# A change to a kernel

A Trainium2 kernel in raw Bass. Each change is traced through the code before it is run; then its result is given, and at the end why.

## The inputs

From the reference program:

~~~python
D_MODEL = 1024
BATCH = 1
SEQ = 512
DEPTH = 1
MEM_LEN = 256
D_MIX = D_MODEL
DN_HEAD_DIM = 128
DN_HEADS = (D_MIX // 2) // DN_HEAD_DIM
D_DN = DN_HEADS * DN_HEAD_DIM
D_RG = D_MIX - D_DN
RG_BLOCKS = 4
RG_BLOCK_W = D_RG // RG_BLOCKS
RG_C = 8.0
CONV_WIDTH = 4
CHUNK = 64
XA_HEADS = 4
XA_HEAD_DIM = D_MODEL // XA_HEADS
N_EXPERTS = 32
TOP_K = 4
D_FF = D_MODEL
SWIGLU_LIMIT = 7.0
SWIGLU_ALPHA = 1.702
MOE_BLOCK = 128
EPS = 1e-6
kernel_name = "hybrid_deltanet_rglru_memxattn_moe"
~~~

The reference program's inputs, by name, type and shape:

~~~text
x: float32 [1, 512, 1024]
mem: float32 [1, 256, 1024]
norm_mix: float32 [1, 1024]
w_in: float32 [1, 1024, 3080]
dn_conv: float32 [1, 4, 1536]
dn_a_log: float32 [1, 4]
dn_dt_bias: float32 [1, 4]
dn_norm: float32 [1, 128]
rg_conv: float32 [1, 4, 512]
rg_conv_b: float32 [1, 512]
rg_w_a: float32 [1, 4, 128, 128]
rg_b_a: float32 [1, 4, 128]
rg_w_x: float32 [1, 4, 128, 128]
rg_b_x: float32 [1, 4, 128]
rg_lambda: float32 [1, 512]
w_out: float32 [1, 1024, 1024]
norm_cross: float32 [1, 1024]
norm_mem: float32 [1, 1024]
w_cq: float32 [1, 1024, 1024]
w_ckv: float32 [1, 1024, 2048]
w_co: float32 [1, 1024, 1024]
norm_moe: float32 [1, 1024]
w_router: float32 [1, 1024, 32]
b_router: float32 [1, 32]
w_gate: float32 [1, 32, 1024, 1024]
b_gate: float32 [1, 32, 1024]
w_up: float32 [1, 32, 1024, 1024]
b_up: float32 [1, 32, 1024]
w_down: float32 [1, 32, 1024, 1024]
b_down: float32 [1, 32, 1024]
norm_final: float32 [1024]
~~~

## The kernel

This version passes the check below. Parts that the changes do not touch are left out, as marked.

~~~python
import math
from contextlib import ExitStack
import concourse.bass as bass
from concourse import mybir
ALU = mybir.AluOpType
ACT = mybir.ActivationFunctionType
AX_X = mybir.AxisListType.X
F32 = mybir.dt.float32
BF16 = mybir.dt.bfloat16
F32R = mybir.dt.float32r
I32 = mybir.dt.int32
U32 = mybir.dt.uint32
# ... lines 13 to 15 left out
def build_layer(nc, x, mem, norm_mix, w_in, dn_conv, dn_a_log, dn_dt_bias, dn_norm, rg_conv, rg_conv_b,
# ... lines 17 to 22 left out
    HALF = KT // 2
# ... lines 24 to 49 left out
    with ExitStack() as ctx:
# ... lines 51 to 54 left out
        ps = ctx.enter_context(nc.psum_tensor("ps", [P, 8, 512], F32))
        def quarters(bank):
            return ps[:, bank, :].rearrange("p (c f) -> p c f", c=4)
# ... lines 58 to 61 left out
        xs_t, hs_t = (sb(n, [P, 4, P]) for n in ("xs_t", "hs_t"))
# ... lines 63 to 68 left out
        ident = sb("ident", [P, P])
# ... lines 70 to 181 left out
        ba_done, ba_ready, g_ready, gp_done, gp_ready = sem("ba_done"), sem("ba_ready"), sem("g_ready"), sem("gp_done"), sem("gp_ready")
# ... lines 183 to 210 left out
        hst_done, HST_DONE, hst_ready, HST_READY = gp_done, 1, ba_done, 2
# ... lines 212 to 218 left out
        down_done, y_ready, rows_there = sem("down_done"), sem("y_ready"), sem("rows_there")
# ... lines 220 to 385 left out
        def _(pool):
# ... lines 387 to 392 left out
            link(pool.memset(ident[:], 0.0))
            pool.affine_select(out=ident[:], in_=ident[:], compare_op=ALU.not_equal, fill=1.0, base=0,
# ... lines 395 to 539 left out
            def block_rows_out(b):
                pool.wait_ge(y_ready, at(b, 2, 2))
# ... lines 542 to 618 left out
        def _(act):
# ... lines 620 to 638 left out
            def norm_rows(src, s, waits=()):
# ... lines 640 to 646 left out
                act.activation(xn[:, s % 2], src, ACT.Copy, scale=rstd[:, s:s + 1]).then_inc(xn_ready, 1)
            def piece_hi(f):
# ... lines 649 to 654 left out
                act.activation(parts_of(f, 0), piece(f), ACT.Copy).then_inc(wfh_ready, 1)
            def normed_hi(s, src):
                t = (s if s < NT else s - MT) % NT
                act.wait_ge(tr_evac, 2 * (s + 1))
                act.activation(act_hi[:, :, t * P:(t + 1) * P], src[:, :, t * P:(t + 1) * P], ACT.Copy).then_inc(ah_ready, 1)
# ... lines 660 to 676 left out
            def tap(j, r, nj, bias):
# ... lines 678 to 680 left out
                if bias is None:
                    act.activation(chan[:, j], ps[:, j % 6], ACT.Copy, scale=w3).then_inc(tap_ready, 1)
# ... lines 683 to 692 left out
            def sums_of(j):
                act.wait_ge(l2_done, j + 1)
                act.activation(chan[:, 16 + j], ps[:, 6 + j % 2], ACT.Copy).then_inc(l2_evac, 1)
            for j in range(24):
# ... lines 697 to 731 left out
                if j == 1:
                    act.wait_ge(bias_split, 1)
                    act.activation(b_hi, b_f, ACT.Copy).then_inc(bias_split, 1)
# ... lines 735 to 764 left out
            def rg_hi(n):
                act.wait_ge(rg_done, n + 1)
                act.activation(act_hi[:, n], chan[:, 20 + n], ACT.Copy).then_inc(ah_ready, 1)
            for h in range(H):
                act.wait_ge(x1t_done, h + 1)
                act.activation(y_m[:, h], ps[:, X1_BANK[h]], ACT.Copy).then_inc(y1_ready, 1)
            for i in range(24):
# ... lines 772 to 776 left out
                act.activation(q_m[:, i % 2], ps[:, 3 * (i % 2)], ACT.Copy).then_inc(qm_ready, 1)
                if 2 <= i < 22:
                    act.wait_ge(x1t_done, H + i - 1)
                    act.activation(x_m[:, (i - 2) % 4], ps[:, 3 * (i % 2) + 2], ACT.Copy).then_inc(x_lev, 1)
# ... lines 781 to 791 left out
            for h in range(H):
                act.wait_ge(wt_done, h + 1)
                act.activation(chan[:, 4 + h], ps[:, 6 + h % 2], ACT.Copy, scale=-1.0).then_inc(wt_ready, 1)
            for c in range(NT):
                for h in range(H):
# ... lines 797 to 799 left out
                    act.activation(vnew[:, h * P:(h + 1) * P], ps[:, h % 2, 0:P], ACT.Copy).then_inc(vn_ready, 1)
# ... lines 801 to 811 left out
            for h in range(H):
# ... lines 813 to 815 left out
                act.activation(act_hi[:, (6, 7, 4, 5)[h]], chan[:, 12 + h], ACT.Copy).then_inc(ah_ready, 1)
# ... lines 817 to 824 left out
            for m in range(MT):
                ms = slice(m * P, (m + 1) * P)
                act.wait_ge(tr_evac, 2 * (NT + m + 1))
                act.activation(mem_hi[:, :, ms], mem_t[:, :, ms], ACT.Copy).then_inc(ah_ready, 1)
# ... lines 829 to 832 left out
            def v_copy(i):
                act.wait_ge(mk_mm, 9 + i)
                act.activation(extra[:, 4 + i // 2 + 2 * (i % 2)], ps[:, i], ACT.Copy).then_inc(mk_evac, 1)
            piece_hi(F_CK)
            piece_hi(F_CK + 1)
            for i in range(KT):
                act.wait_ge(mk_mm, i + 1)
                act.activation(extra[:, 0:4, :].rearrange("p a t -> p (a t)")[:, i * M:(i + 1) * M], ps[:, i % 4, 0:M], ACT.Copy).then_inc(mk_evac, 1)
# ... lines 841 to 858 left out
            def query_copy(i):
                act.wait_ge(*used(F_CQ + i))
                act.activation(chan[:, i], ps[:, i % 2], ACT.Copy).then_inc(q_evac, 1)
# ... lines 862 to 872 left out
            def prob_copies(h):
                for m in range(MT):
                    act.wait_ge(pt_mm, 2 * h + m + 1)
                    act.activation(chan[:, 8 + 2 * h + m], ps[:, 4 + m], ACT.Copy).then_inc(pt_evac, 1)
            def value_hi(h):
                for i in (2 * h, 2 * h + 1):
                    act.wait_ge(o_mm, i + 1)
                    act.activation(act_hi[:, i], ps[:, 6 + i % 2], ACT.Copy).then_inc(ah_ready, 1)
# ... lines 881 to 915 left out
                link(act.activation(sq_scr[:, 512:D], resid[:, t, 512:D], ACT.Square, accum_out=ss[:, s:s + 1]))
                act.activation(rms[:, s:s + 1], ss[:, s:s + 1], ACT.Sqrt, scale=1.0 / D, bias=rms[:, s:s + 1]).then_inc(stat_ready, 1)
            def scaled_h2(t):
                s = 2 * NT + MT + t
                act.wait_ge(rows_ready, t + 1)
                act.wait_ge(rstd_ready, s + 1)
                act.activation(row_buf[t], row_buf[t], ACT.Copy, scale=rstd[:, s:s + 1]).then_inc(xn_ready, 1)
            def hi(c, block=None):
                m = (GM + c // KT) % 3
                k = c % KT
                if c % KT == 0:
                    slot = 2 * m
                    act.wait_ge(w_in_slot[slot], base[m] + 16 if block is None else at(block, 32, base[m] + 16))
                act.activation(split_w(c, 0), ring[:, m, k], ACT.Copy).then_inc(hi_ready, 1)
            def hi_free(c, n):
                act.wait_ge(split_used, at(n, SPLIT, c - NSPLIT + 1))
            for c in range(3, N_CO):
                if c < N_CO - 2:
                    piece_hi(F_CO + c + 2)
                if c in (8, 10):
                    norm_h2(c // 2 - 4)
                if c in (11, 13):
                    scaled_h2((c - 11) // 2)
            half_h2(2)
            half_h2(3)
            hi(0)
            hi(1)
            rest_h2(2)
            rest_h2(3)
            scaled_h2(2)
            scaled_h2(3)
            act.wait_ge(co_mm, 8)
            hi(2)
            hi(3)
            act.wait_ge(top_ready, NT + 1)
            act.activation(gates[:], gates[:], ACT.Exp).then_inc(gexp_ready, 1)
            act.wait_ge(lg_mm, NT)
            hi(4)
            hi(5)
            xt = ps[:, 6:8, :].rearrange("p b f -> p (b f)")
            for i in range(2):
                act.wait_ge(hn_out[i], 16 * (NT // 2))
            act.wait_ge(x0_mm, 1)
            act.activation(x_hi[:, 0:512], xt[:, 0:512], ACT.Copy).then_inc(x0_hi, 1)
            act.wait_ge(xgt_done, 1)
            act.activation(x_hi[:, 512:D], xt[:, 512:D], ACT.Copy).then_inc(xhi_ready, 1)
            act.wait_ge(codes_ready, 1)
            n_pairs = act.value_load(nblocks[0:1, 0:1], min_val=MIN_PAIRS, max_val=SLOTS - 1)
            def expert_hi(b):
                for c in range(NSPLIT, 13):
                    hi_free(c, b)
                    hi(c, b)
                act.wait_ge(split_used, at(b, SPLIT, KT))
                act.activation(gs, ps[:, 0:2, :].rearrange("p b f -> p (b f)"), ACT.Sigmoid, scale=1.702).then_inc(sg_ready, 1)
                for c in range(13, 22):
                    hi_free(c, b)
                    hi(c, b)
                for i in range(2):
                    act.wait_ge(hidt_done, at(b, 2, i + 1))
                    act.activation(hid_hi[:, i * 512:(i + 1) * 512], ps[:, 2 + i], ACT.Copy).then_inc(hidhi_ready, 1)
                act.wait_ge(xs_done, b[0] + (XS + 1))
                act.activation(xs_t[:], quarters(6), ACT.Copy).then_inc(xs_ready, 1)
                for c in range(22, SPLIT):
                    hi_free(c, b)
                    hi(c, b)
            def next_x_hi(b):
                act.wait_ge(xgt_done, at(b, 1, 2))
                act.activation(x_hi[:], xt, ACT.Copy).then_inc(xhi_ready, 1)
            def scaled_rows(b):
                act.wait_ge(gate_in, at(b, 16, 16))
                for i in range(2):
                    act.wait_ge(*((down_done, at(b, 1, 1)) if i == 0 else (split_used, at(b, SPLIT, SPLIT))))
                    act.activation(y_sb[:, i * 512:(i + 1) * 512], ps[:, 4 + i], ACT.Copy, scale=gate_sb[:]).then_inc(y_ready, 1)
            def next_hi(c, b):
                hi_free(SPLIT + c, b)
                if c == 0:
                    act.wait_ge(w_in_slot[2 * GM], at(b, 32, base[GM] + 48))
                act.activation(split_w(c, 0), ring[:, GM, c], ACT.Copy).then_inc(hi_ready, 1)
            def half_gate(n):
                act.wait_ge(s_used, n * 3 + (S_USED + 1))
# ... lines 996 to 1002 stand in the diff
                act.activation(y_s[:], ps[:, 4], ACT.Copy, scale=gate_s).then_inc(ys_ready, 1)
            with act.Fori(0, n_pairs) as n:
                expert_hi((n, 0))
                scaled_rows((n, 0))
                half_gate(n)
                half_hidden(n)
                next_x_hi((n, 0))
                for c in range(NSPLIT):
                    if c == NSPLIT - 1:
                        half_scaled(n)
                    next_hi(c, (n, 0))
            expert_hi((n_pairs, 0))
            scaled_rows((n_pairs, 0))
            act.wait_ge(gain_in, 16 * 4)
            act.wait_ge(split_used, at((n_pairs, 0), SPLIT, SPLIT - NSPLIT + 1))
            act.activation(bd_parts[0:3 * E], bd_rows[0:3 * E], ACT.Copy).then_inc(bias_split, 1)
            half_gate(n_pairs)
            act.wait_ge(xgt_done, n_pairs + 2)
            act.activation(g_stack, ps[0:3 * E, 6, :], ACT.Copy).then_inc(xhi_ready, 1)
            half_hidden(n_pairs)
            half_scaled(n_pairs)
            for t in range(NT):
                act.wait_ge(sum_ready, SUM + t + 1)
                if t >= 1:
                    act.wait_ge(stat_ready, 14 + t)
                link(act.activation(up, resid_end[:, t], ACT.Square, accum_out=ss[:, t:t + 1]))
                act.activation(rms[:, t:t + 1], ss[:, t:t + 1], ACT.Sqrt, scale=1.0 / D, bias=eps_t).then_inc(stat_ready, 1)
        @block.tensor
        def _(pe):
            def transposes(s, first=None):
                pe.wait_ge(xn_ready, s + 1)
                for b in range(2):
                    bank = (2 * (s % 2) + 4 if first is None else first) + b
                    if first is not None:
                        pe.wait_ge(h1_ready, 4)
                    else:
                        pe.wait_ge(tr_evac, 2 * (s - 2) + b + 1)
                    for k in range(4):
                        last = pe.transpose(quarters(bank)[:, k], xn[:, s % 2, (4 * b + k) * P:(4 * b + k + 1) * P], ident[:])
                    last.then_inc(tr_done, 1)
            def fill_wait(n, bank):
                for _ in range(n):
                    pe.matmul(ps[:, bank, 0:2 * P], sel[:, 0], sel[:, :, :].rearrange("p j f -> p (j f)"), start=True, stop=True)
            pe.wait_ge(sel_ready, 1)
            fill_wait(40, 1)
            pe.wait_ge(consts_ready, 3)
            for t in range(NT):
                pe.wait_ge(resid_in[t], 16)
                pe.wait_ge(xn_ready, t + 1)
                for b in range(2):
                    bank = 2 * (t % 2) + 4 + b
                    if t >= 2:
                        pe.wait_ge(tr_evac, 2 * (t - 2) + b + 1)
                    for k in range(4):
                        last = pe.matmul(quarters(bank)[:, k], resid[:, t, (4 * b + k) * P:(4 * b + k + 1) * P], diag[:, t], start=True, stop=True)
                    last.then_inc(tr_done, 1)
                if t == 0:
                    pe.wait_ge(par_in, 16 * 11)
                    pe.transpose(ps[:, 0, 0:P], par_rows[:], ident[:]).then_inc(par_t, 1)
            pe.wait_ge(par_ready, 1)
            pe.wait_ge(tr_evac, 2 * NT)
            pe.wait_ge(ba_in, 16)
            for k in range(KT):
                last = pe.matmul(ps[0:2 * H, 7], w_ba[:, k], chan[:, k], start=(k == 0), stop=(k == KT - 1))
            last.then_inc(ba_done, 1)
            def ba_tokens():
                pe.wait_ge(ba_ready, 1)
                for t in range(NT):
                    last = pe.transpose(ps[:, 7, 8 * t:8 * t + 8], ba_t[:, t * P:(t + 1) * P], ident[0:2 * H, 0:2 * H])
                last.then_inc(ba_done, 1)
            def by_channels(f, o, a_hi=act_hi, a_lo=act_lo):
                for k in range(KT):
                    for w, a in ((0, a_hi), (1, a_hi), (0, a_lo)):
                        last = pe.matmul(o, parts_of(f, w)[:, k], a[:, k], start=(k == 0 and w == 0 and a is a_hi),
                                         stop=(k == KT - 1 and a is a_lo))
                return last
            for j in range(24):
                pe.wait_ge(al_ready, NT)
                pe.wait_ge(wfl_ready, j + 1)
                if j >= 6:
# ... lines 1083 to 1108 left out
            def head_products(h):
                for w in range(4):
                    if h > 0:
                        pe.wait_ge(kk_evac, 4 * (h - 1) + w + 1)
                    for c in range(4):
                        kc = chan[:, 4 + h, c * P:(c + 1) * P]
                        o = quarters(4 + w)[:, c]
# ... lines 1116 to 1119 left out
                        elif w == 2:
                            last = pe.transpose(o, kc, ident[:])
                        else:
                            last = pe.transpose(o, chan[:, 8 + h, c * P:(c + 1) * P], ident[:])
                    last.then_inc(kk_done, 1)
            def first_inverse(h):
                pe.wait_ge(x1_ready, h + 1)
                for c in range(4):
                    last = pe.transpose(quarters(X1_BANK[h])[:, c], quart(x_m[:, h])[:, c], ident[:])
# ... lines 1129 to 1148 left out
            def level_q(i):
# ... lines 1150 to 1155 left out
                for c in range(4):
                    last = pe.matmul(quarters(3 * (i % 2))[:, c], quart(as_m[:, i % 2])[:, c], quart(y_m[:, h])[:, c], start=True, stop=True)
                last.then_inc(qm_done, 1)
            def level_p(i):
# ... lines 1160 to 1165 left out
                for c in range(4):
                    qc, xc = quart(q_m[:, i % 2])[:, c], quart(x_m[:, h])[:, c]
                    last = pe.matmul(quarters(3 * (i % 2) + 1)[:, c], xc, qc, start=True, stop=True)
                last.then_inc(p_done, 1)
            def level_t(i):
# ... lines 1171 to 1173 left out
                for c in range(4):
                    last = pe.transpose(quarters(3 * (i % 2) + 2)[:, c], quart(y_m[:, i % 4])[:, c], ident[:])
# ... lines 1176 to 1183 left out
            for h in range(H):
# ... lines 1185 to 1187 left out
                for c in range(4):
                    last = pe.matmul(quarters(6 + h % 2)[:, c], quart(chan[:, 4 + h])[:, c], quart(y_m[:, h])[:, c], start=True, stop=True)
# ... lines 1190 to 1192 left out
            for c in range(NT):
# ... lines 1194 to 1204 left out
                for h in range(H):
# ... lines 1206 to 1208 left out
                    o = quarters(4 + h)[:, c]
# ... lines 1210 to 1288 left out
            def prob_transposes(h):
                pe.wait_ge(p_ready, h + 1)
                pr = xn[:, h % 2].rearrange("p (t m) -> p t m", t=NT)
                for m in range(MT):
                    if h >= 1:
                        pe.wait_ge(pt_evac, 2 * (h - 1) + m + 1)
                    for t in range(NT):
                        last = pe.transpose(quarters(4 + m)[:, t], pr[:, t, m * P:(m + 1) * P], ident[:])
# ... lines 1297 to 1334 left out
            def h2_transposes(t, b, bank, count):
                pe.wait_ge(h2_ready, (2 if t < 2 else 6) + t % 2 + 1 if b == 1 else (4 if t < 2 else 5 + t % 2))
                pe.wait_ge(tr_evac, 2 * (2 * NT + MT) + count)
                for k in range(4):
                    last = pe.transpose(quarters(bank)[:, k], resid[:, t, (4 * b + k) * P:(4 * b + k + 1) * P], ident[:])
# ... lines 1340 to 1381 left out
            for b in range(2):
                for k in range(4):
                    for t in range(NT):
                        rk = row_buf[t][:, (4 * b + k) * P:(4 * b + k + 1) * P]
                        last = pe.matmul(quarters(6 + b)[:, k], rk, oh_first[:, t], start=(t == 0), stop=(t == NT - 1))
                last.then_inc(x0_mm if b == 0 else xgt_done, 1)
            def gathered_transposes(halves=(0, 1)):
                for b in halves:
                    for k in range(4):
                        last = pe.transpose(quarters(6 + b)[:, k], xg[:, (4 * b + k) * P:(4 * b + k + 1) * P], ident[:])
                if b == 1:
                    last.then_inc(xgt_done, 1)
# ... lines 1394 to 1399 left out
            pe.wait_ge(tab_step, 2)
            pe.matmul(ps[0:1, 4, 0:2 * SLOTS], extra[:, 7, 484:485], ident[:, 0:2 * SLOTS], start=True, stop=True).then_inc(tab_mm, 1)
            pe.wait_ge(codes_ready, 1)
            n_pairs = pe.value_load(nblocks[0:1, 0:1], min_val=MIN_PAIRS, max_val=SLOTS - 1)
            UP_BIAS = 4
            def bias_rows(j):
                for i in range(2):
                    last = pe.matmul(ps[:, 2 * j + i], sel[:, j], bias4[:, i * 512:(i + 1) * 512], start=True, stop=False)
                return last
            pe.wait_ge(bias4_in, 16)
            bias_rows(0)
            def expert(b):
                def tile(bank, c, i, a, last_k):
                    for part, (w, xp) in enumerate(((0, a[0]), (1, a[0]), (0, a[1]))):
                        o = pe.matmul(ps[:, bank + i], xp[:, c % KT * P:(c % KT + 1) * P], split_w(c, w)[:, i * 512:(i + 1) * 512],
                                      start=False, stop=(last_k and part == 2))
                    return o
                x_parts = (x_hi, x_lo)
                pe.wait_ge(xlo_ready, at(b, 1, 1))
                for j in range(2):
                    for k in range(KT if j == 0 else KT - 3):
                        c = KT * j + k
                        pe.wait_ge(lo_ready, at(b, SPLIT, c + 1))
                        if c == UP_BIAS:
                            bias_rows(1).then_inc(bias4_used, 1)
                        for xp, part in ((x_hi, 0), (x_hi, 1), (x_lo, 0)):
                            for i in range(2):
                                last = pe.matmul(ps[:, 2 * j + i], xp[:, k * P:(k + 1) * P], split_w(c, part)[:, i * 512:(i + 1) * 512],
                                                 start=False, stop=(k == KT - 1 and xp is x_lo))
                        last.then_inc(split_used, 1)
                for i in range(2):
                    for c in range(GU - 3, GU):
                        if i == 0:
                            pe.wait_ge(lo_ready, at(b, SPLIT, c + 1))
                        last = tile(2, c, i, x_parts, c == GU - 1)
                        if i == 1:
                            last.then_inc(split_used, 1)
                    if i == 0:
                        last.then_inc(up_half, 1)
                pe.wait_ge(xs_in, b[0] * 16 + 16)
                for k in range(4):
                    last = pe.transpose(quarters(6)[:, k], xg_s[:, k * P:(k + 1) * P], ident[:])
                last.then_inc(xs_done, 1)
                hk = hid.rearrange("t (h p k) -> t h k p", h=2, k=HALF)
                for h in range(2):
                    pe.wait_ge(hid_ready, at(b, 2, h + 1))
                    for k in range(4):
                        last = pe.transpose(quarters(2 + h)[:, k], hk[:, h, k], ident[:])
                    last.then_inc(hidt_done, 1)
                    if h == 0:
                        pe.wait_ge(bias_s_in, b[0] * 16 + 16)
                        for j in range(2):
                            last = pe.matmul(ps[:, j], sel_s[:, j], bias_s[:], start=True, stop=False)
                        last.then_inc(s_front, 1)
                pe.wait_ge(ys_ready, b[0] + YS)
                for k in range(KT):
                    c = GU + k
                    pe.wait_ge(lo_ready, at(b, SPLIT, c + 1))
                    if k % HALF == 0:
                        pe.wait_ge(hidhi_ready, at(b, 2, k // HALF + 1))
                    for xp, part in ((hid_hi, 0), (hid_hi, 1), (hid_lo, 0)):
                        if xp is hid_lo and k % HALF == 0:
                            pe.wait_ge(hidlo_ready, at(b, 2, k // HALF + 1))
                        for i in range(2):
                            last = pe.matmul(ps[:, 4 + i], xp[:, k * P:(k + 1) * P], split_w(c, part)[:, i * 512:(i + 1) * 512],
                                             start=(k == 0 and xp is hid_hi and part == 0), stop=(k == KT - 1 and xp is hid_lo))
                            if k == KT - 1 and xp is hid_lo and i == 0:
                                last.then_inc(down_done, 1)
                    last.then_inc(split_used, 1)
            def half_block(n, last_block=False):
                def columns(bank, j, x):
                    pe.wait_ge(w_in_slot[2 * ((GM + j) % 3)], n * 32 + (base[(GM + j) % 3] + 32))
                    for c in range(KT):
                        for i in range(2):
                            last = pe.matmul(ps[i * HP:(i + 1) * HP, bank], x[:, c % HALF, c // HALF * HP:(c // HALF + 1) * HP],
                                             ring[:, (GM + j) % 3, c, i * 512:(i + 1) * 512], start=(j == 2 and c == 0), stop=(c == KT - 1))
                    last.then_inc(s_used, 1)
                pe.wait_ge(xs_ready, n + (XS + 1))
                columns(0, 0, xs_t)
                columns(1, 1, xs_t)
# ... lines 1480 to 1485 stand in the diff
                        last = pe.transpose(ps[0:3 * E, 6, t * P:(t + 1) * P], g_parts[:, t], ident[:])
                    last.then_inc(xgt_done, 1)
# ... lines 1488 to 1502 stand in the diff
                    for t in range(2):
# ... lines 1504 to 1510 stand in the diff
            def last_bias(t, i):
                pe.matmul(ps[:, LAST_BANKS[t][i]], g_stack[:, t * P:(t + 1) * P], bd_parts[0:3 * E, i * 512:(i + 1) * 512], start=True, stop=False)
            pe.wait_ge(sel_s_ready, SEL_S)
            with pe.Fori(0, n_pairs) as n:
                expert((n, 0))
                half_block(n)
            expert((n_pairs, 0))
            half_block(n_pairs, last_block=True)
            pe.wait_ge(iota_ready, 3)
            pe.wait_ge(ys_ready, n_pairs + (YS + 1))
            for t in range(NT):
                if t == 3:
                    last_bias(3, 0)
                for i in range(2):
                    last = pe.matmul(ps[:, LAST_BANKS[t][i]], last_oh[i * HP:(i + 1) * HP, t * P:(t + 1) * P], y_s[i * HP:(i + 1) * HP, :],
                                     start=False, stop=True)
                last.then_inc(sum_mm, 1)
        @block.vector
        def _(dve):
            chain = [0]
            def link(ins):
                chain[0] += 1
                ins.then_inc(dve_c, 1)
                dve.wait_ge(dve_c, chain[0])
            dve.memset(par_rows[:], 0.0).then_inc(par_clear, 1)
            dve.memset(eps_t, EPS).then_inc(par_clear, 1)
            def recip_rms(s):
                dve.wait_ge(stat_ready, s + 1)
                dve.reciprocal(rstd[:, s:s + 1], rms[:, s:s + 1]).then_inc(rstd_ready, 1)
            def evac_t(s, gain, dst, first=None):
                for b in range(2):
                    dve.wait_ge(tr_done, 2 * s + b + 1)
                    g = par[:, gain + 4 * b:gain + 4 * b + 4].unsqueeze(2).to_broadcast([P, 4, P])
                    bank = (2 * (s % 2) + 4 if first is None else first) + b
                    dve.tensor_tensor(dst(b), quarters(bank), g, ALU.mult).then_inc(tr_evac, 1)
            dve.wait_ge(consts_ready, 3)
            dve.tensor_copy(sel[:], extra[:, 7, 0:2 * P].rearrange("p (j f) -> p j f", j=2)).then_inc(sel_ready, 1)
            def piece_lo(f):
                dve.wait_ge(wfh_ready, f + 1)
                dve.tensor_tensor(parts_of(f, 1), piece(f), parts_of(f, 0), ALU.subtract).then_inc(wfl_ready, 1)
            def normed_lo(t, count, src):
                dve.wait_ge(ah_ready, count)
                ts = slice(t * P, (t + 1) * P)
                dve.tensor_tensor(act_lo[:, :, ts], src[:, :, ts], act_hi[:, :, ts], ALU.subtract).then_inc(al_ready, 1)
            for t in range(NT + 2):
                if t < NT:
                    recip_rms(t)
                    dve.wait_ge(rstd_ready, t + 1)
                    dve.tensor_scalar(diag[:, t], ident[:], rstd[:, t:t + 1], None, ALU.mult).then_inc(xn_ready, 1)
                if t == 1:
                    dve.wait_ge(par_t, 1)
                    dve.tensor_copy(par[:], ps[:, 0, 0:P]).then_inc(par_ready, 1)
                    dve.wait_ge(par_ready, 1)
                if t >= 2:
                    evac_t(t - 2, R_MIX, lambda b: chan[:, 4 * b:4 * b + 4, (t - 2) * P:(t - 1) * P])
            for t in (1, 3):
                normed_lo(t, t + 1, chan[:, 0:8])
            piece_lo(0)
            piece_lo(1)
            dve.wait_ge(ba_done, 1)
            dve.tensor_copy(ba_t, ps[0:2 * H, 7]).then_inc(ba_ready, 1)
            bt = ps[:, 7, 0:32].rearrange("p (c w) -> p w c", c=4)
            v3 = lambda a: a.rearrange("p (h c) -> p h c", h=4)
            def gates_of_ba():
                dve.wait_ge(ba_done, 2)
                dve.wait_ge(small_in, 16 * 4)
                dve.tensor_copy(v3(beta), bt[:, 0:4])
                dve.tensor_tensor(v3(sp_in[:, 0:16]), bt[:, 4:8], dtb.unsqueeze(2).to_broadcast([P, 4, 4]), ALU.add)
                link(dve.tensor_scalar(sp_in[:, 16:20], par[:, R_LAM:R_LAM + 4], -1.0, None, ALU.mult))
                dve.scalar_tensor_tensor(out=sp_s, in0=sp_in, scalar=-1.0, in1=sp_in, op0=ALU.mult, op1=ALU.max).then_inc(sp_ready, 1)
                dve.wait_ge(exp_small, 1)
                link(dve.tensor_scalar(sp_s, sp_e, 2.0, None, ALU.add))
                link(dve.reciprocal(sp_s, sp_s))
                link(dve.tensor_tensor(sp_s, sp_s, sp_e, ALU.mult))
                link(dve.tensor_tensor(sp_s2, sp_s, sp_s, ALU.mult))
                link(dve.tensor_scalar(sp_e, sp_s2, 1.0 / 17, None, ALU.mult))
                for d in (15, 13, 11, 9, 7, 5, 3):
                    link(dve.scalar_tensor_tensor(out=sp_e, in0=sp_e, scalar=1.0 / d, in1=sp_s2, op0=ALU.add, op1=ALU.mult))
                link(dve.scalar_tensor_tensor(out=sp_e, in0=sp_e, scalar=1.0, in1=sp_s, op0=ALU.add, op1=ALU.mult))
                link(dve.tensor_scalar(sp_e, sp_e, 2.0, None, ALU.mult))
# ... lines 1591 to 1636 left out
            for h in range(H):
# ... lines 1638 to 1640 left out
                link(dve.tensor_tensor(quart(a_m[:, h]), quarters(h), g4.to_broadcast([P, 4, P]), ALU.subtract))
                dve.tensor_tensor(kdf[:, 4 * h:4 * h + 4].unsqueeze(2), quarters(h)[:, :, P - 1:P], g4, ALU.subtract).then_inc(kd_in, 1)
# ... lines 1643 to 1647 left out
            def first_level(h):
                dve.wait_ge(as_ready, h + 1)
                dve.tensor_tensor(quart(x_m[:, h]), ident[:].unsqueeze(1).to_broadcast([P, 4, P]), quart(as_m[:, h % 2]), ALU.subtract).then_inc(x1_ready, 1)
            for h in range(H):
# ... lines 1652 to 1654 left out
                for c in range(4):
                    ins = dve.scalar_tensor_tensor(out=quart(a_m[:, h])[:, c], in0=quarters(4)[:, c], scalar=beta[:, 4 * h + c:4 * h + c + 1],
# ... lines 1657 to 1660 left out
                dve.tensor_tensor(quart(qkt[:, h]), quarters(5), quart(qkt[:, h]), ALU.mult).then_inc(kk_evac, 1)
                dve.wait_ge(kk_done, 4 * h + 3)
                dve.tensor_tensor(quart(chan[:, 4 + h]), quarters(6), bc(beg), ALU.mult)
                if h == 0:
                    dve.wait_ge(kdf_ready, 2)
                dve.tensor_tensor(quart(kdec[:, h]), quarters(6), bc(kdf), ALU.mult).then_inc(kk_evac, 1)
                dve.wait_ge(kk_done, 4 * h + 4)
                dve.tensor_tensor(quart(chan[:, 8 + h]), quarters(7), bc(beta), ALU.mult).then_inc(kk_evac, 1)
# ... lines 1669 to 1815 left out
            def evac_h2(t, b, bank, count):
                dve.wait_ge(tr_done, 2 * S2 + count)
                dve.tensor_copy(chan[:, 16 + 4 * b:20 + 4 * b, t * P:(t + 1) * P], quarters(bank)).then_inc(tr_evac, 1)
# ... lines 1819 to 1949 left out
            dve.wait_ge(xhi_ready, 1)
            dve.tensor_tensor(x_lo[:, 512:D], xt[:, 512:D], x_hi[:, 512:D], ALU.subtract).then_inc(xlo_ready, 1)
            dve.wait_ge(tab_mm, 1)
            free = extra[:, 2, P:P + E * CAP + 1]
            link(dve.tensor_scalar(free[:, 0:E * CAP], ps[:, 3, 0:E * CAP], 0.0, ef[:, 417:418], ALU.is_equal, ALU.mult))
            dve.memset(free[:, E * CAP:E * CAP + 1], float(NOBODY))
            link(dve.scalar_tensor_tensor(out=free[:, 0:E * CAP], in0=ps[:, 3, 0:E * CAP], scalar=-1.0, in1=free[:, 0:E * CAP], op0=ALU.add, op1=ALU.add))
            link(dve.tensor_copy(row_tab, free))
            dve.tensor_scalar(tok_tab, row_tab, 2, None, ALU.arith_shift_right).then_inc(tab_step, 1)
            dve.wait_ge(acc_in, 16 * NT)
            dve.tensor_copy(row_tab_s, row_tab)
            dve.tensor_scalar(tok_tab_s, row_tab, 2, 1, ALU.arith_shift_right, ALU.arith_shift_left).then_inc(tab_s_ready, 1)
            lo(4, 5)
            dve.wait_ge(gexp_ready, 1)
            link(dve.tensor_reduce(top[:, 40:44], gates[:], AX_X, ALU.add))
            link(dve.reciprocal(top[:, 40:44], top[:, 40:44]))
            link(dve.tensor_tensor(gates[:], gates[:], top[:, 40:44].unsqueeze(2).to_broadcast([P, NT, TOPK]), ALU.mult))
            dve.wait_ge(tab_mm, 2)
            link(dve.tensor_scalar(extra[0:1, 7, 416:416 + 2 * SLOTS], ps[0:1, 4, 0:2 * SLOTS], float(E * CAP), None, ALU.add))
            link(dve.tensor_copy(codes[:], extra[0:1, 7, 416:416 + 2 * SLOTS]))
            link(dve.tensor_scalar(experts[:], codes[:], 2, None, ALU.arith_shift_right))
            dve.tensor_scalar(experts[:], experts[:], E - 1, None, ALU.min).then_inc(codes_ready, 1)
            lo(5, 6)
            dve.wait_ge(codes_ready, 1)
            n_pairs = dve.value_load(nblocks[0:1, 0:1], min_val=MIN_PAIRS, max_val=SLOTS - 1)
            def gate_table():
                one = extra[:, 5, 256:512].rearrange("p (t k e) -> p t k e", t=2, k=TOPK)
                for t in range(0, NT, 2):
                    for u in range(2):
                        ins = dve.tensor_tensor(one[:, u], e_row.unsqueeze(1).to_broadcast([P, TOPK, E]),
                                                tf4[:, t + u].unsqueeze(2).to_broadcast([P, TOPK, E]), ALU.is_equal)
                    link(ins)
                    for u in range(2):
                        ins = dve.tensor_tensor(one[:, u], one[:, u], gates[:, t + u].unsqueeze(2).to_broadcast([P, TOPK, E]), ALU.mult)
                    link(ins)
                    for u in range(2):
                        ins = dve.tensor_reduce(g_parts[:, t + u, 2 * E:3 * E], one[:, u].rearrange("p k e -> p e k"), AX_X, ALU.add)
                    link(ins)
                for c in range(2):
                    ins = dve.tensor_copy(g_parts[:, :, E * c:E * (c + 1)].bitcast(F32R), g_parts[:, :, 2 * E:3 * E])
                link(ins)
                dve.tensor_tensor(g_parts[:, :, 2 * E:3 * E], g_parts[:, :, 2 * E:3 * E], g_parts[:, :, 0:E], ALU.subtract).then_inc(iota_ready, 1)
            def expert_lo(b):
                for c in range(NSPLIT, 13):
                    lo(c, at(b, SPLIT, c + 1))
                dve.wait_ge(sg_ready, at(b, 1, 1))
                dve.tensor_tensor(gs, ps[:, 0:2, :].rearrange("p b f -> p (b f)"), gs, ALU.mult).then_inc(gs_ready, 1)
                for c in range(13, 18):
                    lo(c, at(b, SPLIT, c + 1))
                for i in range(2):
                    hs = slice(i * 512, (i + 1) * 512)
                    if i == 0:
                        dve.wait_ge(up_half, at(b, 1, 1))
                        dve.wait_ge(gs_ready, at(b, 1, 1))
                    else:
                        dve.wait_ge(split_used, at(b, SPLIT, GU))
                    dve.tensor_scalar(up[:, hs], ps[:, 2 + i], 8.0, -6.0, ALU.min, ALU.max).then_inc(up_ready, 1)
                    dve.wait_ge(up_ready, at(b, 2, i + 1))
                    dve.scalar_tensor_tensor(out=hid[:, hs], in0=gs[:, hs], scalar=CLIP, in1=up[:, hs], op0=ALU.min, op1=ALU.mult).then_inc(hid_ready, 1)
                lo(18, at(b, SPLIT, 19))
                for i in range(2):
                    dve.wait_ge(hidhi_ready, at(b, 2, i + 1))
                    dve.tensor_tensor(hid_lo[:, i * 512:(i + 1) * 512], ps[:, 2 + i], hid_hi[:, i * 512:(i + 1) * 512], ALU.subtract).then_inc(hidlo_ready, 1)
                    if i == 0:
                        lo(19, at(b, SPLIT, 20))
                lo(20, at(b, SPLIT, 21))
                lo(21, at(b, SPLIT, 22))
                for c in range(22, SPLIT):
                    lo(c, at(b, SPLIT, c + 1))
            def next_x_lo(b):
                dve.wait_ge(xhi_ready, at(b, 1, 2))
                dve.tensor_tensor(x_lo[:], xt, x_hi[:], ALU.subtract).then_inc(xlo_ready, 1)
            def next_lo(b):
                for c in range(NSPLIT):
                    lo(c, at(b, SPLIT, SPLIT + c + 1))
            def half_hidden(n):
                dve.wait_ge(sgs_ready, n + (HS + 1))
                dve.tensor_tensor(gs_s[:], ps[:, 0], gs_s[:], ALU.mult).then_inc(gss_ready, 1)
                dve.wait_ge(s_used, n * 3 + (S_USED + 2))
                dve.tensor_scalar(up_s[:], ps[:, 1], 8.0, -6.0, ALU.min, ALU.max).then_inc(ups_ready, 1)
# ... lines 2030 to 2035 stand in the diff
                next_x_lo((n, 0))
                next_lo((n, 0))
            expert_lo((n_pairs, 0))
            gate_table()
            dve.wait_ge(bias_split, 4)
            dve.tensor_tensor(bd_parts[E:2 * E], bd_rows[E:2 * E], bd_parts[E:2 * E], ALU.subtract).then_inc(bias_split, 1)
            half_hidden(n_pairs)
            def scaled(t):
                dve.wait_ge(stat_ready, 15 + t)
                dve.reciprocal(rstd[:, t:t + 1], rms[:, t:t + 1]).then_inc(rstd_ready, 1)
                dve.wait_ge(rstd_ready, 15 + t)
                if t == 0:
                    dve.wait_ge(nf_in, 16)
                dve.scalar_tensor_tensor(out=resid_end[:, t], in0=resid_end[:, t], scalar=rstd[:, t:t + 1], in1=nf_row, op0=ALU.mult, op1=ALU.mult).then_inc(fin_ready, 1)
            for t in range(NT):
                dve.wait_ge(resid_in[t], 32)
                dve.wait_ge(sum_mm, SUM_MM + t + 1)
                b = LAST_BANKS[t][0]
                dve.tensor_tensor(resid_end[:, t], resid_end[:, t], ps[:, b:b + 2, :].rearrange("p b f -> p (b f)"), ALU.add).then_inc(sum_ready, 1)
                if t >= 2:
                    scaled(t - 2)
            scaled(2)
            scaled(3)
_INS = ["x", "mem", "norm_mix", "w_in", "dn_conv", "dn_a_log", "dn_dt_bias", "dn_norm", "rg_conv", "rg_conv_b",
        "rg_w_a", "rg_b_a", "rg_w_x", "rg_b_x", "rg_lambda", "w_out", "norm_cross", "norm_mem", "w_cq", "w_ckv",
        "w_co", "norm_moe", "w_router", "b_router", "w_gate", "b_gate", "w_up", "b_up", "w_down", "b_down",
        "norm_final"]
def kernel(**inputs):
    import numpy as _np
    import concourse.bacc as _bacc
    from concourse import mybir as _mybir
    from concourse.bass_utils import run_bass_kernel_spmd as _run
    nc = _bacc.Bacc("TRN2", target_bir_lowering=False, num_devices=1)
    arrays, args = {}, []
    for name in _INS:
        a = _np.ascontiguousarray(inputs[name])
        arrays[f"in_{name}_dram"] = a
        args.append(nc.dram_tensor(f"in_{name}_dram", a.shape, _mybir.dt.from_np(a.dtype), kind="ExternalInput").ap())
    shape = inputs["x"].shape
    args.append(nc.dram_tensor("out_0_dram", shape, _mybir.dt.float32, kind="ExternalOutput").ap())
    build_layer(nc, *args)
    r = _run(nc, [arrays], core_ids=[0])
    return r.results[0]["out_0_dram"]
~~~

## The check

Each version is built for the chip and then run in the instruction-level simulator with its race detector on. The run must end, and the outputs must be finite and agree with the reference within bounds. A version can fail by a data race, a semaphore race, a deadlock, NaN or inf, wrong values, a read of memory that it has not written, or a refusal by the build. The simulator fills memory that was never written with NaN and refuses most reads of bytes that still belong to an earlier tile.

## Change 1, to the kernel above

~~~diff
--- before.py
+++ after.py
@@ -996,7 +996,7 @@
                 act.activation(gs_s[:], ps[:, 0], ACT.Sigmoid, scale=1.702).then_inc(sgs_ready, 1)
             def half_hidden(n):
                 act.wait_ge(hst_done, n + (HST_DONE + 1))
-                act.activation(hs_t[:], quarters(2), ACT.Copy).then_inc(hst_ready, 1)
+                act.activation(hs_t[:, 0:2], quarters(2)[:, 0:2], ACT.Copy).then_inc(hst_ready, 1)
             def half_scaled(n):
                 act.wait_ge(gates_in, n * 16 + 16)
                 act.wait_ge(s_used, n * 3 + (S_USED + 3))
@@ -1480,6 +1480,8 @@
                 if not last_block:
                     pe.wait_ge(xg_in, n * 16 + 16)
                     gathered_transposes((0,))
+                    pe.wait_ge(y_ready, n * 2 + 2)
+                    gathered_transposes((1,))
                 else:
                     pe.wait_ge(iota_ready, 2)
                     for t in range(NT):
@@ -1488,15 +1490,14 @@
                 pe.wait_ge(hids_ready, n + (HS + 1))
                 hk = hid_s[:, :].rearrange("t (p k) -> t k p", k=HALF)
                 for k in range(HALF):
-                    last = pe.transpose(quarters(2)[:, k], hk[:, k], ident[:])
+                    last = pe.transpose(quarters(2 + k // 2)[:, k % 2], hk[:, k], ident[:])
                 last.then_inc(hst_done, 1)
-                pe.wait_ge(y_ready, n * 2 + 2)
                 if not last_block:
-                    gathered_transposes((1,))
                     pe.wait_ge(bias4_in, n * 16 + 32)
                     bias_rows(0)
-                    pe.wait_ge(hst_ready, n + (HST_READY + 1))
+                    pe.wait_ge(hst_ready, n * 2 + (HST_READY + 2))
                 else:
+                    pe.wait_ge(y_ready, n * 2 + 2)
                     pe.wait_ge(xhi_ready, n_pairs + 2)
                     pe.wait_ge(bias_split, 5)
                     pe.wait_ge(hidlo_ready, n * 2 + 2)
@@ -1504,7 +1505,7 @@
                         for i in range(2):
                             last_bias(t, i)
                     last_bias(3, 1)
-                    pe.wait_ge(hst_ready, n + (HST_READY + 1))
+                    pe.wait_ge(hst_ready, n * 2 + (HST_READY + 2))
                     last_bias(2, 0)
                     last_bias(2, 1)
                 columns(4, 2, hs_t)
@@ -2030,6 +2031,8 @@
                 dve.wait_ge(gss_ready, n + (HS + 1))
                 dve.wait_ge(ups_ready, n + (HS + 1))
                 dve.scalar_tensor_tensor(out=hid_s[:], in0=gs_s[:], scalar=CLIP, in1=up_s[:], op0=ALU.min, op1=ALU.mult).then_inc(hids_ready, 1)
+                dve.wait_ge(hst_done, n + (HST_DONE + 1))
+                dve.tensor_copy(hs_t[:, 2:4], quarters(3)[:, 0:2]).then_inc(hst_ready, 1)
             with dve.Fori(0, n_pairs) as n:
                 expert_lo((n, 0))
                 half_hidden(n)
~~~

### Trace

**Step 1. Hunks in order.**
- ACT `half_hidden`: the copy shrinks from all of bank 2 to `quarters(2)[:, 0:2]` into `hs_t[:, 0:2]`. It still waits on `hst_done` and increments `hst_ready`.
- PE `half_block`, not last: `y_ready >= n*2+2` and `gathered_transposes((1,))` (bank 7, `xg`, `xgt_done`) move ahead of the `hids_ready` wait.
- PE: the four transposes of `hid_s` go to banks 2 and 3, two quarters each. The last block keeps its `y_ready` wait after `hst_done`. `hst_ready` is awaited at `n*2 + (HST_READY+2)`.
- PE last block: the same count before `last_bias(2, ·)`.
- DVE `half_hidden`: new wait on `hst_done` and `tensor_copy(hs_t[:, 2:4], quarters(3)[:, 0:2])`, which increments `hst_ready`.

**Step 2. Indices.** `HALF` = 8 // 2 = 4.
- k=0 goes to bank 2 quarter 0, k=1 to bank 2 quarter 1, k=2 to bank 3 quarter 0, k=3 to bank 3 quarter 1.
- ACT fills `hs_t[:, 0]` and `hs_t[:, 1]` from k=0,1. DVE fills 2 and 3 from k=2,3.
- `columns(4, 2, hs_t)` reads `x[:, c % HALF, ...]`, so all four planes are written, each from its own k.
- Both copies are [128, 2, 128] on each side. DVE has one PSUM input and an SBUF output, which is legal, and the dtypes are those ACT's copy already used.

**Step 3. Semaphore counts.** `hst_done, HST_DONE, hst_ready, HST_READY = gp_done, 1, ba_done, 2`. Does the base of 2 hold? `ba_done` gets one increment after the `w_ba` matmuls and one in `ba_tokens`, total 2.
- n=0: ACT and DVE each add one, giving 4; PE waits for 0+4.
- n=1: 6, against a wait for 2+4 = 6.
- Last, n=n_pairs: 2·n_pairs+4 on both sides.

Can one engine's increment stand in for the other's? The next increments need the next `hst_done`, which PE issues only after this wait. Each wait therefore needs both increments of its own block. `hst_done` is awaited at n+2 by both readers, and PE cannot reach the next value before both have answered. Whether a hidden line of another engine also waits on `hst_ready` is not visible.

**Step 4. Is bank 3 free when k=2,3 are transposed into it?** Its users in `expert(b)` are:
- the up product, read by DVE `tensor_scalar(up[:, hs], ps[:, 2 + i], ...)`;
- `hid` transposes, read by ACT into `hid_hi` and by DVE into `hid_lo`.

At k=4 of the down loop PE waits on `hidhi_ready, at(b, 2, 2)` and `hidlo_ready, at(b, 2, 2)`. These are the completions of the last reads of bank 3, and the `up` read precedes `hid_ready`. Between then and `half_block`, down writes banks 4 and 5, and the half columns write 0 and 1. Bank 3 is free, with no accumulation group open in it.

**Step 5. When is bank 3 overwritten afterwards?** In a loop trip the next write is `bias_rows(1)` at `c == UP_BIAS` of the next `expert`. PE has by then passed `hst_ready` at n*2+4, which includes the DVE read. `bias_rows` has `start=True`, so `has_written` bits set by the transposes are cleared for the bank and cannot turn into an unwanted sum. `bias_rows(0)` runs while ACT and DVE may still be reading, but on banks 0 and 1. Their half-block readers (sigmoid, `gs_s`, `up_s`) precede `hids_ready`.

**Step 6. Last block.** Does some `last_bias` touch bank 3 before the `hst_ready` wait? `LAST_BANKS` itself is left out. The sum reads `ps[:, b:b + 2, :]`, so each pair is consecutive. `last_bias(3, 0)` waits for `ys_ready`, which fits bank 4, the half down output, and makes t=3 the pair 4,5. The pair held back until `hst_ready` is t=2, including bank 2. With four disjoint pairs over eight banks, that pair must be 2,3. Both `last_bias(2, ·)` calls follow the wait, so ACT's and DVE's reads are finished.

**Step 7. Banks at the same time.** ACT reads bank 2, DVE bank 3. The PSUM rule of the Trainium skill forbids two engines on one bank × quadrant together; these are distinct banks. PE meanwhile writes 0,1 in a loop trip, or 0,1,6,7 and 5 in the tail. `hst_done` sits on the last transpose, and TensorE matmuls complete in program order according to the skill, so bank 2's earlier transposes are complete as well.

**Step 8. `hs_t` write after read.** The previous reader is PE's `columns(4, 2, hs_t)` of block n-1. DVE's write follows `hst_done` of block n, issued and completed after those matmuls. ACT's does too. The two writers touch disjoint planes. First trip: both halves are written before PE's first read.

**Step 9. Moved bank 7 transposes.** `xg` is guarded by the `xg_in` wait just before. Bank 7's previous readers, `next_x_hi` and `next_x_lo` of the block before, are closed by `xlo_ready, at(b, 1, 1)` at the head of `expert`. `xgt_done` now rises before `hst_done`.
- Does ACT write `x_hi` too early? `next_x_hi` still comes after ACT's `half_hidden`, and all expert matmuls precede `xgt_done` in PE order.
- A refill of `xg` on `xgt_done` is sound, since both halves of the transposes are complete.
- A hidden user of `xgt_done` that relied on the `hid_s` transposes having finished cannot be seen.
- The y half: `columns(4, ...)` overwrites bank 4 after the `y_ready` wait, which remains ahead of it in both branches.

**Step 10. Cycles.** PE now waits for `y_ready` before `hids_ready`. ACT produces `y_ready` in `scaled_rows`, before `half_gate`; it needs `down_done` and `split_used`, both already issued, and `gate_in`. As `hids_ready` needs `sgs_ready` from `half_gate`, that dependence on `scaled_rows` already stood.

DVE's new wait needs `hst_done`. PE reaches it after `hids_ready`, which DVE increments just before. `xg_in` was already awaited at this point. In the tail, PE's waits for `xhi_ready`, `bias_split` 5 and `hidlo_ready` are met by ACT and DVE instructions placed before their `half_hidden`. In a loop trip DVE then enters `next_x_lo` needing ACT's `xhi_ready`, and ACT's `half_hidden` needs only `hst_done`. No cycle closes.

**Step 11. Weighing.** No printed line yields a fault. The riskiest new access is DVE's read of bank 3, closed before it by `hidlo_ready`/`hidhi_ready` and after it by the `hst_ready` wait at `n * 2 + (HST_READY + 2)`. The remaining risk lies in unseen users of `xgt_done` or `hst_ready`. The forecast is a pass.

Verdict before the run: it passes the check (chance of passing: 89 in 100).

### Result

The version passed the check. It also gave the right result on a Trainium2 chip.

## Why change 1 passed

A near version failed with a data race:

~~~text
PsumBankConflict: PSUM bank conflict (core 0): Activation READ(ps) and the earlier DVE READ(ps) both use PSUM bank 2, partitions 0-31, and nothing orders them: the earlier instruction is DVE instruction #540 and engine Activation is only synchronized with DVE instructions through #539.
Prior Instruction I-6758 : DVE TensorCopy wait:S[gp_done]>=R[DVE_tmp_6744] out=[dt.float32@hs_t_set+256:[[512, 128], [1, 256]]] in=[dt.float32@ps_set+1280:[[4096, 128], [1, 256]]]  update:S[ba_done]++1
[cut]
~~~

From that version to this one:

~~~diff
--- before.py
+++ after.py
@@ -1491,5 +1491,5 @@
                 hk = hid_s[:, :].rearrange("t (p k) -> t k p", k=HALF)
                 for k in range(HALF):
-                    last = pe.transpose(quarters(2)[:, k], hk[:, k], ident[:])
+                    last = pe.transpose(quarters(2 + k // 2)[:, k % 2], hk[:, k], ident[:])
                 last.then_inc(hst_done, 1)
                 if not last_block:
@@ -2033,5 +2033,5 @@
                 dve.scalar_tensor_tensor(out=hid_s[:], in0=gs_s[:], scalar=CLIP, in1=up_s[:], op0=ALU.min, op1=ALU.mult).then_inc(hids_ready, 1)
                 dve.wait_ge(hst_done, n + (HST_DONE + 1))
-                dve.tensor_copy(hs_t[:, 2:4], quarters(2)[:, 2:4]).then_inc(hst_ready, 1)
+                dve.tensor_copy(hs_t[:, 2:4], quarters(3)[:, 0:2]).then_inc(hst_ready, 1)
             with dve.Fori(0, n_pairs) as n:
                 expert_lo((n, 0))
~~~

The risk is two engines copying out different halves of the transposed data from one PSUM bank with no order between them. ACT's copy of `quarters(2)[:, 0:2]` and DVE's copy into `hs_t[:, 2:4]` both wait only on `hst_done`.

Here the transposes write `quarters(2 + k // 2)[:, k % 2]`, so k=0,1 land in bank 2 and k=2,3 in bank 3. DVE reads `quarters(3)[:, 0:2]`, so the engines use different banks.

The near version transposed all four into `quarters(2)`, and DVE read `quarters(2)[:, 2:4]`. Its message names that copy: `ps_set+1280` is 2·512 + 256, the start of the third quarter of bank 2. The Activation read it met is likely the `quarters(2)[:, 0:2]` copy. The columns are disjoint, but the message counts bank and partitions. The PSUM skill page states the same rule, reads against reads included, and says the hardware does not arbitrate.

Bank 3 is free beforehand, because the down loop's waits on `hidhi_ready` and `hidlo_ready` cover its last readers. Afterwards `pe.wait_ge(hst_ready, n * 2 + (HST_READY + 2))` requires both copies. This version ran clean in the simulator and correct on the chip; the near version on a chip is not run.

The trace in hindsight. The forecast was right. Step 7 decided it: ACT reads bank 2 and DVE bank 3, under the bank × quadrant rule. Steps 3, 4 and 5 close the counts and bank 3's life before and after. Step 6, and the tail banks in step 7, rested on a guess at `LAST_BANKS`, whose definition is left out. Steps 3 and 9 left open unseen users of `hst_ready` and `xgt_done`; the checker's pass shows that none of them races or hangs in the case run.

To carry over. When one engine's PSUM copy is split between ScalarE and VectorE behind the same wait, check that the halves lie in different banks (or quadrants), since disjoint columns of one bank still conflict even for two reads; then check that the bank's next writer waits for both copies.
